# Attention output transposes moved from PSUM bank 5 to bank 7, with added waits around reused scratch buffers (`hf`, `kz`, the attention scratch)

A Trainium2 kernel in raw Bass, reviewed for correctness before it was run.

## The reference

~~~python
import math
import jax, jax.numpy as jnp
from jax import lax
import numpy as np
D_MODEL = 2048
BATCH = 1
SEQ = 256
DEPTH = 2
N_A_LAYERS = DEPTH // 2
N_B_LAYERS = DEPTH - N_A_LAYERS
SSM_EXPAND = 2
D_INNER = SSM_EXPAND * D_MODEL
SSM_HEADDIM = 64
N_SSM_HEADS = D_INNER // SSM_HEADDIM
N_SSM_GROUPS = 8
HEADS_PER_GROUP = N_SSM_HEADS // N_SSM_GROUPS
D_STATE = 128
CONV_W = 4
SSD_CHUNK = 128
GN = N_SSM_GROUPS * D_STATE
CONV_DIM = D_INNER + 2 * GN
D_IN_PROJ = D_INNER + CONV_DIM + N_SSM_HEADS
HEAD_DIM = 64
N_Q_HEADS = D_MODEL // HEAD_DIM
N_KV_HEADS = 8
Q_PER_KV = N_Q_HEADS // N_KV_HEADS
WINDOW = 128
KV_WIDTH = N_KV_HEADS * HEAD_DIM
ROPE_THETA = 10000.0
ATTN_SCALE = 1.0 / math.sqrt(HEAD_DIM)
D_FF = 4 * D_MODEL
DEEPNORM_ALPHA = (2.0 * DEPTH) ** 0.25
DEEPNORM_BETA = (8.0 * DEPTH) ** -0.25
LN_EPS = 1e-5
RMS_EPS = 1e-5
kernel_name = 'yoco_ssd_swa_sink_hybrid'
def _layernorm(x, g, b):
    xf = x.astype(jnp.float32)
    mu = jnp.mean(xf, axis=-1, keepdims=True)
    var = jnp.mean(jnp.square(xf - mu), axis=-1, keepdims=True)
    y = (xf - mu) * lax.rsqrt(var + LN_EPS) * g.astype(jnp.float32) + b.astype(jnp.float32)
    return y.astype(x.dtype)
def _ssd_chunked_scan(xs, dt, A, Bm, Cm):
    bsz, length = xs.shape[0], xs.shape[1]
    n_chunks = length // SSD_CHUNK
    def to_chunks(t):
        return jnp.moveaxis(t.reshape(bsz, n_chunks, SSD_CHUNK, *t.shape[2:]), 1, 0)
    xdt = xs.astype(jnp.float32) * dt[..., None]
    dA = dt * A
    causal = jnp.tril(jnp.ones((SSD_CHUNK, SSD_CHUNK), dtype=bool))
    def step(state, inp):
        xdt_c, dA_c, b_c, c_c = inp
        cs = jnp.cumsum(dA_c, axis=1)
        seg = cs[:, :, None] - cs[:, None, :]
        decay = jnp.exp(jnp.where(causal[None, :, :, None, None], seg, -jnp.inf))
        cb = jnp.einsum('bign,bjgn->bgij', c_c, b_c)
        y_intra = jnp.einsum('bgij,bijgh,bjghp->bighp', cb, decay, xdt_c)
        y_inter = jnp.einsum('bign,bghpn->bighp', c_c, state) * jnp.exp(cs)[..., None]
        to_end = jnp.exp(cs[:, -1:] - cs)
        new_state = (state * jnp.exp(cs[:, -1])[..., None, None]
                     + jnp.einsum('bjgn,bjgh,bjghp->bghpn', b_c, to_end, xdt_c))
        return new_state, y_intra + y_inter
    state0 = jnp.zeros((bsz, N_SSM_GROUPS, HEADS_PER_GROUP, SSM_HEADDIM, D_STATE), jnp.float32)
    _, y = lax.scan(step, state0, (to_chunks(xdt), to_chunks(dA),
                                   to_chunks(Bm.astype(jnp.float32)),
                                   to_chunks(Cm.astype(jnp.float32))))
    return jnp.moveaxis(y, 0, 1).reshape(bsz, length, N_SSM_GROUPS, HEADS_PER_GROUP, SSM_HEADDIM)
def _mamba2_mixer(h, w_in, conv_w, conv_b, dt_bias, A_log, D_skip, norm_w, w_out):
    bsz, length, _ = h.shape
    zxbcdt = h @ w_in
    z = zxbcdt[..., :D_INNER]
    xbc = zxbcdt[..., D_INNER:D_INNER + CONV_DIM]
    dt_raw = zxbcdt[..., D_INNER + CONV_DIM:]
    xbc = lax.conv_general_dilated(
        xbc, conv_w[:, None, :].astype(xbc.dtype), window_strides=(1,),
        padding=[(CONV_W - 1, 0)], dimension_numbers=('NWC', 'WIO', 'NWC'),
        feature_group_count=CONV_DIM)
    xbc = jax.nn.silu(xbc + conv_b)
    xs = xbc[..., :D_INNER].reshape(bsz, length, N_SSM_GROUPS, HEADS_PER_GROUP, SSM_HEADDIM)
    Bm = xbc[..., D_INNER:D_INNER + GN].reshape(bsz, length, N_SSM_GROUPS, D_STATE)
    Cm = xbc[..., D_INNER + GN:].reshape(bsz, length, N_SSM_GROUPS, D_STATE)
    dt = jax.nn.softplus(dt_raw.astype(jnp.float32) + dt_bias.astype(jnp.float32))
    dt = dt.reshape(bsz, length, N_SSM_GROUPS, HEADS_PER_GROUP)
    A = -jnp.exp(A_log.astype(jnp.float32)).reshape(N_SSM_GROUPS, HEADS_PER_GROUP)
    y = _ssd_chunked_scan(xs, dt, A, Bm, Cm)
    y = y + D_skip.astype(jnp.float32).reshape(N_SSM_GROUPS, HEADS_PER_GROUP)[..., None] * xs.astype(jnp.float32)
    y = y.reshape(bsz, length, D_INNER) * jax.nn.silu(z.astype(jnp.float32))
    yg = y.reshape(bsz, length, N_SSM_GROUPS, D_INNER // N_SSM_GROUPS)
    yg = yg * lax.rsqrt(jnp.mean(jnp.square(yg), axis=-1, keepdims=True) + RMS_EPS)
    y = yg.reshape(bsz, length, D_INNER) * norm_w.astype(jnp.float32)
    return y.astype(h.dtype) @ w_out
def _rope_tables(length):
    inv_freq = ROPE_THETA ** (-jnp.arange(0, HEAD_DIM, 2, dtype=jnp.float32) / HEAD_DIM)
    ang = jnp.arange(length, dtype=jnp.float32)[:, None] * inv_freq[None, :]
    return jnp.cos(ang), jnp.sin(ang)
def _rope(t, cos, sin):
    tf = t.astype(jnp.float32)
    t1, t2 = tf[..., :HEAD_DIM // 2], tf[..., HEAD_DIM // 2:]
    c, s = cos[None, :, None, :], sin[None, :, None, :]
    return jnp.concatenate([t1 * c - t2 * s, t2 * c + t1 * s], axis=-1).astype(t.dtype)
def _shared_kv(h, kv_w, cos, sin):
    bsz, length, _ = h.shape
    kv = h @ kv_w
    k = kv[..., :KV_WIDTH].reshape(bsz, length, N_KV_HEADS, HEAD_DIM)
    v = kv[..., KV_WIDTH:].reshape(bsz, length, N_KV_HEADS, HEAD_DIM)
    return _rope(k, cos, sin), v
def _swa_sink_attention(h, w_q, sinks, w_o, k, v, cos, sin):
    bsz, length, _ = h.shape
    n_blocks = length // WINDOW
    q = _rope((h @ w_q).reshape(bsz, length, N_Q_HEADS, HEAD_DIM), cos, sin)
    qb = jnp.moveaxis(q.reshape(bsz, n_blocks, WINDOW, N_KV_HEADS, Q_PER_KV, HEAD_DIM), 1, 0)
    def band(t):
        tp = jnp.pad(t, ((0, 0), (WINDOW, 0), (0, 0), (0, 0)))
        prev = tp[:, :length].reshape(bsz, n_blocks, WINDOW, N_KV_HEADS, HEAD_DIM)
        cur = t.reshape(bsz, n_blocks, WINDOW, N_KV_HEADS, HEAD_DIM)
        return jnp.moveaxis(jnp.concatenate([prev, cur], axis=2), 1, 0)
    kb, vb = band(k), band(v)
    qi = jnp.arange(WINDOW)[:, None]
    kc = jnp.arange(2 * WINDOW)[None, :]
    dist = qi + WINDOW - kc
    in_band = (dist >= 0) & (dist < WINDOW)
    sink = sinks.astype(jnp.float32).reshape(N_KV_HEADS, Q_PER_KV)[None, :, :, None, None]
    def one_block(args):
        q_blk, k_blk, v_blk, blk_idx = args
        s = jnp.einsum('bqkgd,bckd->bkgqc', q_blk, k_blk).astype(jnp.float32) * ATTN_SCALE
        valid = in_band & ((blk_idx > 0) | (kc >= WINDOW))
        s = jnp.where(valid, s, -jnp.inf)
        m = jnp.maximum(jnp.max(s, axis=-1, keepdims=True), sink)
        p = jnp.exp(s - m)
        w = p / (jnp.sum(p, axis=-1, keepdims=True) + jnp.exp(sink - m))
        return jnp.einsum('bkgqc,bckd->bqkgd', w.astype(v_blk.dtype), v_blk)
    o = lax.map(one_block, (qb, kb, vb, jnp.arange(n_blocks)))
    o = jnp.moveaxis(o, 0, 1).reshape(bsz, length, N_Q_HEADS * HEAD_DIM)
    return o @ w_o
def _sqrelu_mlp(h, w1, w2):
    return jnp.square(jax.nn.relu(h @ w1)) @ w2
def setup_inputs(seed: int = 0) -> dict:
    key = jax.random.key(seed)
    ks = jax.random.split(key, 20)
    f32 = jnp.float32
    nrm = lambda k, shape, scale: jax.random.normal(k, shape, f32) * scale
    x = jax.random.normal(ks[0], (BATCH, SEQ, D_MODEL), f32)
    a_w_in = nrm(ks[1], (N_A_LAYERS, D_MODEL, D_IN_PROJ), D_MODEL ** -0.5)
    a_conv_w = nrm(ks[2], (N_A_LAYERS, CONV_W, CONV_DIM), CONV_W ** -0.5)
    a_conv_b = nrm(ks[3], (N_A_LAYERS, CONV_DIM), 0.02)
    dt0 = jnp.exp(jax.random.uniform(ks[4], (N_A_LAYERS, N_SSM_HEADS), f32,
                                     math.log(1e-3), math.log(1e-1)))
    a_dt_bias = dt0 + jnp.log(-jnp.expm1(-dt0))
    a_A_log = jnp.log(jax.random.uniform(ks[5], (N_A_LAYERS, N_SSM_HEADS), f32, 1.0, 16.0))
    a_D = 1.0 + nrm(ks[6], (N_A_LAYERS, N_SSM_HEADS), 0.1)
    a_norm_w = 1.0 + nrm(ks[7], (N_A_LAYERS, D_INNER), 0.02)
    a_w_out = nrm(ks[8], (N_A_LAYERS, D_INNER, D_MODEL), DEEPNORM_BETA * D_INNER ** -0.5)
    kv_w = jnp.concatenate([
        nrm(ks[9], (D_MODEL, KV_WIDTH), D_MODEL ** -0.5),
        nrm(ks[10], (D_MODEL, KV_WIDTH), DEEPNORM_BETA * D_MODEL ** -0.5)], axis=1)
    b_w_q = nrm(ks[11], (N_B_LAYERS, D_MODEL, N_Q_HEADS * HEAD_DIM), D_MODEL ** -0.5)
    b_sinks = nrm(ks[12], (N_B_LAYERS, N_Q_HEADS), 0.5)
    b_w_o = nrm(ks[13], (N_B_LAYERS, N_Q_HEADS * HEAD_DIM, D_MODEL),
                DEEPNORM_BETA * (N_Q_HEADS * HEAD_DIM) ** -0.5)
    mlp_w1 = nrm(ks[14], (DEPTH, D_MODEL, D_FF), DEEPNORM_BETA * D_MODEL ** -0.5)
    mlp_w2 = nrm(ks[15], (DEPTH, D_FF, D_MODEL), DEEPNORM_BETA * D_FF ** -0.5)
    ln_g = 1.0 + nrm(ks[16], (DEPTH, 2, D_MODEL), 0.02)
    ln_b = nrm(ks[17], (DEPTH, 2, D_MODEL), 0.02)
    return {'x': x, 'a_w_in': a_w_in, 'a_conv_w': a_conv_w, 'a_conv_b': a_conv_b,
            'a_dt_bias': a_dt_bias, 'a_A_log': a_A_log, 'a_D': a_D, 'a_norm_w': a_norm_w,
            'a_w_out': a_w_out, 'kv_w': kv_w, 'b_w_q': b_w_q, 'b_sinks': b_sinks,
            'b_w_o': b_w_o, 'mlp_w1': mlp_w1, 'mlp_w2': mlp_w2, 'ln_g': ln_g, 'ln_b': ln_b}
def reference(x, a_w_in, a_conv_w, a_conv_b, a_dt_bias, a_A_log, a_D, a_norm_w, a_w_out,
              kv_w, b_w_q, b_sinks, b_w_o, mlp_w1, mlp_w2, ln_g, ln_b):
    length = x.shape[1]
    cos, sin = _rope_tables(length)
    h = x
    k_shared, v_shared = None, None
    for layer in range(DEPTH):
        if layer < N_A_LAYERS:
            mix = _mamba2_mixer(h, a_w_in[layer], a_conv_w[layer], a_conv_b[layer],
                                a_dt_bias[layer], a_A_log[layer], a_D[layer],
                                a_norm_w[layer], a_w_out[layer])
        else:
            if layer == N_A_LAYERS:
                k_shared, v_shared = _shared_kv(h, kv_w, cos, sin)
            j = layer - N_A_LAYERS
            mix = _swa_sink_attention(h, b_w_q[j], b_sinks[j], b_w_o[j],
                                      k_shared, v_shared, cos, sin)
        h = _layernorm(DEEPNORM_ALPHA * h + mix, ln_g[layer, 0], ln_b[layer, 0])
        h = _layernorm(DEEPNORM_ALPHA * h + _sqrelu_mlp(h, mlp_w1[layer], mlp_w2[layer]),
                       ln_g[layer, 1], ln_b[layer, 1])
    return h
_drawn_inputs = setup_inputs
def setup_inputs(seed=0):
    import zlib
    import numpy as np
    out = dict(_drawn_inputs(seed))
    spreads = {}
    factors = {'a_conv_b': 6.149, 'a_norm_w': 23.728, 'b_sinks': 29.712}
    for name, (base, spread) in spreads.items():
        noise = np.random.default_rng([zlib.crc32(name.encode()), seed]).standard_normal(out[name].shape)
        drawn = base * np.exp(spread * noise) if base else spread * noise
        out[name] = __import__('jax').numpy.asarray(drawn.astype(out[name].dtype))
    for name, factor in factors.items():
        out[name] = (out[name] * factor).astype(out[name].dtype)
    return out
~~~

## The kernel before

This version failed with a data race:

~~~text
RaceCondition: Single-core race (core 0)
WRITE(hf_106) without proper synchronization with prior op READ(hf_106) which is DVE instruction #761, but this WRITE is only synchronized with DVE instructions through #756.
Prior Instruction I-17807 : DVE TensorTensor wait:S[act_hi]>=17 out=[dt.float32r@actA_52_set+256:[[8192, 128], [512, 4], [1, 128]]] in=[dt.float32@hf_106_set:[[1024, 128], [1, 512]], dt.float32@actA_52_set:[[8192, 128], [512, 4], [1, 128]]] op=AluOpType.subtract  update:S[act_split]++1
Current Instruction I-17809 : DVE TensorScalarPtr wait:S[full5]>=27 out=[dt.float32@hf_106_set:[[1024, 128], [1, 128]]] in=[dt.float32@ps_set+2560:[[4096, 128], [1, 128]], dt.float32@lng_67_set+4:[[64, 128], [1, 1]], dt.float32@lnb_68_set+4:[[64, 128], [1, 1]]] op0=AluOpType.mult reverse0=False op1=AluOpType.add reverse1=False apply_transpose=False is_tensor_scalar_addr=False is_scalar_tensor_tensor=False is_tensor_tensor_scan=False negate_second_output=False 
~~~

Parts that the change does not touch are left out, as marked.

~~~python
from contextlib import ExitStack, contextmanager
import numpy as np
import concourse.bass as bass
from concourse import mybir
F32 = mybir.dt.float32
F32R = mybir.dt.float32r
ACT = mybir.ActivationFunctionType
ALU = mybir.AluOpType
AX = mybir.AxisListType
P = 128
T = 256
NH = T // P
D = 2048
KT = D // P
DI = 4096
NG = 8
GH = 8
HD = 64
GW = GH * HD
DS = 128
NHD = NG * GH
FF = 8192
KV = 8
QB = 4
WIN = 128
BLK = 512
ALPHA = float((2.0 * 2) ** 0.25)
EPS = 1e-5
SCALE = HD ** -0.5
NEG = -1.0e30
COL_Z, COL_XS, COL_B, COL_C, COL_DT = 0, DI, 2 * DI, 2 * DI + NG * DS, 2 * DI + 2 * NG * DS
CH = 1024
RAW = 4
RING = 8
LEAD = 6
GROUP_CHUNKS = 20
SLAB_CHUNKS = 32
K_ID, K_TRI, K_STRI, K_SMASK, K_AMASK, K_SEL, K_COS, K_SIN, K_END = 0, 128, 256, 384, 512, 768, 832, 896, 960
# ... lines 39 to 74 left out
def build(nc, t, out, stop_after=None):
    sems = {}
    def semaphore(name, step=1):
        sems[name] = (nc.alloc_semaphore(name), step)
    for s in range(RAW):
        semaphore(f"loaded{s}", 16)
    for name in """w_hi w_lo w_used act_hi act_split dve_step act_step pool_step
                   cross xh th zt xT sel xdt m_ready y_ready y_sq rstd yn yT_done
                   nab uexp dt_ready cs_sb cshl mv hn hfull res_ready
                   kv_tok q_tok nm es o_split fsq final0 final1""".split():
        semaphore(name)
    for name in "consts vectors xin xagain bcast gb out".split():
        semaphore(name, 16)
    for b in range(8):
        semaphore(f"full{b}")
        semaphore(f"free{b}")
# ... lines 91 to 101 left out
    y_at = at[0]
    actB = place("actB", [P, KT, 2, T], F32R)
    yT = place("yT", [P, DI // P, T], F32, y_at)
    res_at = at[0]
# ... lines 106 to 179 left out
    vtok = place("vtok", [P, NH, BLK], F32, sel_at)
    otok = put("otok", [P, BLK])
    put = region(scr, scr + 2 * D * 4)
    pb = put("pb", [P, 4, T])
    pT = put("pT", [P, 8, P])
    qT = put("qT", [P, 4, T])
    ps = nc.alloc_psum_tensor("ps", [P, 8, BLK], F32)
# ... lines 187 to 211 left out
    with block:
        @block.sync
        def _(e):
            C = Counts(e, sems)
# ... lines 216 to 261 left out
        def _(e):
            C = Counts(e, sems)
            def emptied(b):
                C[f"free{b}"].now()
            def fill(b, counted=True):
                emptied(b)
                C[f"free{b}"].n += counted
            def chunk():
                s = C["w_lo"].n % RING
                C["w_lo"].next()
                return s
            def row_tile(b, act, ready=()):
                if 0 in ready:
                    C["act_split"].next(2)
                fill(b)
                for h in range(2):
                    s = chunk()
                    for k in range(8):
                        kt = 8 * h + k
                        if kt and kt in ready:
                            C["act_split"].next(2)
                        w = slice(k * P, (k + 1) * P)
                        e.matmul(ps[:, b, :].rearrange("p (a n) -> p a n", a=2), whi[:, s, w], act[:, kt, :, :],
# ... lines 285 to 288 left out
            def column_chunk_products(b0, act, c, ready=0):
                if ready:
                    C["act_split"].next(ready)
                s = chunk()
                for k in range(2):
# ... lines 294 to 302 left out
            def column_block(b0, act, ready=None, after=None):
                if (ready or {}).get(0, 0) == 4:
                    C["act_split"].next(4)
                    ready = {4: 4}
                fill(b0)
# ... lines 308 to 312 left out
            def slab(act, ready=None, after=None):
                for nb in range(4):
                    column_block(2 * (nb % 2), act, ready if nb == 0 else None, after if nb == 0 else None)
            def transposes(b, tiles, counted=True):
                fill(b, counted)
                for i, x in enumerate(tiles):
                    last = e.transpose(ps[:, b, i * P:(i + 1) * P], x, ident[:, :])
                C[f"full{b}"].up(last)
# ... lines 321 to 333 left out
            for g in range(4):
                for h in range(NH):
                    transposes((2 + 2 * g + h) % 8, [xin[:, h, (4 * g + i) * P:(4 * g + i + 1) * P] for i in range(4)],
                               counted=False)
            s = chunk()
            C["act_split"].next(2)
            for h in range(NH):
                fill(2 + h)
            for kt in range(KT):
                if kt % 4 == 0 and kt:
                    C["act_split"].next(2)
                for h in range(NH):
                    tk = slice(h * P, (h + 1) * P)
# ... lines 347 to 352 left out
            def dt_sums():
# ... lines 354 to 359 left out
                fill(5)
                C["full5"].up(e.matmul(ps[:, 5, 0:NHD], kst[:, K_STRI:K_STRI + P], dv[:, 11, 0:NHD],
                                       start=True, stop=True))
            def cs_transposes():
# ... lines 364 to 412 left out
                    transposes(4 + c, [xdt[:, c, i * P:(i + 1) * P] for i in range(4)])
            def group(par, prev=None, first=False):
                pieces = {}
                if prev is not None:
                    pieces = {0: lambda: s1(prev), 1: s2, 2: s3, 3: s4, 4: lambda: s5(prev)}
                if first:
                    pieces = {0: dt_sums, 2: cs_transposes}
                for i in range(6):
                    row_tile(i % 2, actA)
                    if i in pieces:
                        pieces[i]()
                    if i == 0:
                        C["xT"].n += 6
                column_block(2, actA, after={3: [s67]} if prev is not None else None)
            group(0, first=True)
            before = C.state()
            group(1, 0)
            with C.loop(3, before, 2):
                group(0, 1)
                group(1, 0)
            s1(1)
            slab(actA, ready={0: 1, 2: 1, 4: 1, 6: 1},
                 after={0: [s2], 1: [s3], 3: [s4], 5: [lambda: s5(1)], 7: [s67]})
            slab(act1, ready={0: 1, 2: 1, 4: 1, 6: 1})
            def norm_transposes():
                C["hn"].next()
                for g in range(4):
                    for h in range(NH):
                        transposes(g + 4 * (1 - h), [res[:, h, (4 * g + i) * P:(4 * g + i + 1) * P] for i in range(4)],
                                   counted=False)
            def mlp_slab(first):
                for i in range(16):
                    row_tile(4 + i % 2, actA, ready=(0, 4, 8, 12) if first and i == 0 else ())
                slab(actB, ready={c: 2 for c in range(8)})
            def mlp():
                norm_transposes()
                before = C.state()
                mlp_slab(True)
                before["act_split"] += 8
                with C.loop(2, before, 1):
                    mlp_slab(False)
                mlp_slab(False)
            mlp()
            if stop_after == "mlp0":
                return
            norm_transposes()
            column_block(0, actA, ready={0: 4, 4: 4})
            def k_transposes():
                C["kv_tok"].next()
                for h in range(NH):
                    transposes(6 + h, [qtok[:, h, i * P:(i + 1) * P] for i in range(4)])
            def q_transposes():
                C["q_tok"].next()
                for h in range(NH):
                    transposes(6 + h, [qtok[:, h, i * P:(i + 1) * P] for i in range(4)])
            def scores(b, c, j):
                kv = 2 * b + j
                if c == 0:
                    fill(4)
                    e.matmul(ps[:, 4, :].rearrange("p (h n) -> p h n", h=4), ident_r[:, :],
                             amask_r[:, 1, :].unsqueeze(1).broadcast_to([P, 4, P]), start=True, stop=False)
                    for i in range(4):
                        last = e.matmul(ps[:, 4, i * P:(i + 1) * P], qT[:, i, 0:P], kz[:, kv, 0:P],
                                        start=False, stop=(i == 3))
                    C["full4"].up(last)
                    return
                C["o_split"].now()
                for half in range(2):
                    fill(4 + half)
                    e.matmul(ps[:, 4 + half, :].rearrange("p (h n) -> p h n", h=2), ident_r[:, :],
                             amask_r[:, :, :].rearrange("p a n -> p (a n)").unsqueeze(1).broadcast_to([P, 2, 2 * P]),
                             start=True, stop=False)
                    for i in range(2):
                        last = e.matmul(ps[:, 4 + half, i * T:(i + 1) * T], qT[:, 2 * half + i, P:T], kz[:, kv, :],
                                        start=False, stop=(i == 1))
                    C[f"full{4 + half}"].up(last)
            def p_transposes(c):
                C["es"].next()
                if c == 0:
                    transposes(6, [pb[:, i, 0:P] for i in range(4)])
                else:
                    for half in range(2):
                        transposes(6 + half, [pb[:, 2 * half + i // 2, (i % 2) * P:(i % 2 + 1) * P] for i in range(4)])
            def values(b, c, j):
                kv = 2 * b + j
                if c:
                    emptied(7)
                fill(6)
                for i in range(4):
                    for kc in range(1 + c):
                        last = e.matmul(ps[:, 6, i * HD:(i + 1) * HD], pT[:, (1 + c) * i + kc, :],
                                        vtok[:, kc, kv * HD:(kv + 1) * HD], start=(kc == 0), stop=(kc == c))
                C["full6"].up(last)
            def o_transposes():
                emptied(6)
                C["o_split"].now()
                C["o_split"].n += 1
                transposes(5, [otok[:, i * P:(i + 1) * P] for i in range(4)], counted=False)
            UNITS = [(0, 0), (0, 1), (1, 0), (1, 1)]
            def attention(b, between):
                between = list(between)
                def go(k):
                    for f in between[:k]:
                        f()
                    del between[:k]
                q_transposes()
                go(1)
                emptied(6)
                emptied(7)
                scores(b, *UNITS[0])
                go(1)
                for u, (c, j) in enumerate(UNITS):
                    p_transposes(c)
                    if u < 3:
                        scores(b, *UNITS[u + 1])
                    go(1)
                    values(b, c, j)
                    if j == 1:
                        go(1)
                        o_transposes()
                go(8)
            column_block(2, actA, after={3: [k_transposes]})
            column_block(0, actA)
            for b in range(QB):
                b0 = 2 * ((b + 1) % 2)
                if b < QB - 1:
                    fill(b0)
                    fill(b0 + 1)
                    attention(b, [lambda c=c: column_chunk_products(b0, actA, c) for c in range(8)])
                else:
                    C["o_split"].now()
                    fill(0)
                    fill(1)
                    attention(b, [lambda c=c: column_chunk_products(0, actB, c) for c in range(6)])
                    C["o_split"].now()
                    for c in (6, 7):
                        column_chunk_products(0, actB, c)
            for nb in range(1, 4):
                column_block(2 * (nb % 2), actB)
            if stop_after == "attn":
                return
            mlp()
        @block.scalar
        def _(e):
            C = Counts(e, sems)
            C["w_used"].n = -1
            def split_weights():
                i = C["w_hi"].n
                if i < TOTAL:
                    s, r = i % RING, i % RAW
                    C[f"loaded{r}"].next()
# ... lines 564 to 569 left out
            def products():
                C["w_used"].now()
            def hi(dst, src):
                C["act_hi"].up(e.activation(dst, src, ACT.Copy))
            def tiles(b):
                return ps[:, b, :].rearrange("p (t n) -> p t n", n=P)
            for h in range(NH):
# ... lines 577 to 595 left out
            for g in range(4):
                for h in range(NH):
                    b = (2 + 2 * g + h) % 8
                    C[f"full{b}"].next()
                    hi(actA[:, 4 * g:4 * g + 4, 0, h * P:(h + 1) * P], tiles(b))
                if g == 0:
                    for _ in range(LEAD):
# ... lines 603 to 606 left out
            def dt_decays():
                C["cs_sb"].next()
                e.activation(ecs[:, :], dv[:, 9, NHD:2 * NHD], ACT.Exp)
                C["full5"].next()
                C["free5"].up(e.activation(te[:, :], ps[:, 5, 0:NHD], ACT.Exp))
            def dt_cs2():
# ... lines 613 to 637 left out
            def square(c):
                C["y_ready"].next()
                C["y_sq"].up(e.activation(em[:, c, 0:GW], yb[:, c, :], ACT.Square, accum_out=ss[:, c:c + 1]))
                if c:
                    C["full6"].n += 1
                    C["full7"].n += 1
            def scale_y():
                C["rstd"].next()
# ... lines 646 to 704 left out
            def split_y(lo_half):
                act = act1 if lo_half else actA
                for g in range(4):
                    hi(act[:, 4 * g:4 * g + 4, 0, :], yT[:, 16 * lo_half + 4 * g:16 * lo_half + 4 * g + 4, :])
            step()
            z_tanh()
# ... lines 711 to 730 left out
            def norm_hi():
                for g in range(4):
                    for h in range(NH):
                        C["hfull"].next()
                        hi(actA[:, 4 * g:4 * g + 4, 0, h * P:(h + 1) * P],
                           hf[:, (2 * g + h) % 2, :].rearrange("p (t n) -> p t n", n=P))
            def f_hi(i):
                C["fsq"].next()
                hi(actB[:, i, 0, :], fsq[:, i % 2, :])
            def mlp_slab():
                for i in range(SLAB_CHUNKS):
# ... lines 742 to 758 left out
                mlp_slab()
            mlp()
            if stop_after == "mlp0":
                return
            norm_hi()
            print("ACT FULLS", {b: C[f"full{b}"].n for b in FULLS})
            for b, k in FULLS.items():
                C[f"full{b}"].n = k
            def kz_out():
                for h in range(NH):
                    C[f"full{6 + h}"].next()
                    for j in range(2):
                        rows = slice(j * HD, (j + 1) * HD)
                        last = e.activation(kz[rows, :, h * P:(h + 1) * P].rearrange("p (t j) n -> p t j n", j=2)[:, :, j, :],
                                            tiles(6 + h)[rows, :, :], ACT.Copy)
                    C[f"free{6 + h}"].up(last)
            def qT_out():
                for h in range(NH):
                    C[f"full{6 + h}"].next()
                    C[f"free{6 + h}"].up(e.activation(qT[:, :, h * P:(h + 1) * P], tiles(6 + h), ACT.Copy))
            def exps(c):
                C["nm"].next()
                for i in range(4):
                    b = 4 + (i // 2 if c else 0)
                    if c and i % 2 == 0 or i == 0:
                        C[f"full{b}"].next()
                    w = T if c else P
                    k = (i % 2) * T if c else i * P
                    ins = e.activation(pb[:, i, 0:w], ps[:, b, k:k + w], ACT.Exp, bias=nm[:, i:i + 1], scale=SCALE,
                                       accum_out=rs[:, i:i + 1])
                    if c and i % 2 or i == 3:
                        C[f"free{b}"].up(ins)
                C["es"].up(e.activation(es[:, :], sb_[:, :], ACT.Exp))
            def pT_out():
                C["full6"].next()
                C["free6"].up(e.activation(pT[:, 0:4, :], tiles(6), ACT.Copy))
            def attention(b, k=8):
                steps = iter(range(k))
                def go(n=1):
                    for _ in range(n):
                        if next(steps, None) is not None:
                            step()
                go()
                qT_out()
                go()
                for c, j in ((0, 0), (0, 1), (1, 0), (1, 1)):
                    exps(c)
                    pT_out()
                    if c:
                        C["full7"].n += 1
                    go()
                    C["full6"].n += 1
                    if j:
                        C["full5"].next()
                        hi(actB[:, 4 * b:4 * b + 4, 0, c * P:(c + 1) * P], tiles(5))
                        go()
                go(8)
            for i in range(8):
                step()
            for i in range(8):
                step()
                if i == 3:
                    kz_out()
            for i in range(8):
                step()
            for b in range(QB):
                attention(b)
            for i in range(SLAB_CHUNKS - 8):
                step()
            if stop_after == "attn":
                return
            mlp()
        @block.vector
        def _(e):
            C = Counts(e, sems)
            C["w_used"].n = -1
            def split_weights():
                i = C["w_lo"].n
                if i < TOTAL:
                    s, r = i % RING, i % RAW
                    C["w_hi"].next()
                    C["w_lo"].up(e.tensor_tensor(wlo[:, s, :], raw[:, r, :], whi[:, s, :].bitcast(F32), ALU.subtract))
            def step():
                C["w_used"].n += 1
                split_weights()
            def products():
                C["w_used"].now()
            def lo(dst, src, hi_part, name="act_split"):
                C["act_hi"].next()
                C[name].up(e.tensor_tensor(dst, src, hi_part.bitcast(F32), ALU.subtract))
            def link(ins):
                C["dve_step"].up(ins)
                C["dve_step"].now()
            def tiles(b):
                return ps[:, b, :].rearrange("p (t n) -> p t n", n=P)
            def heads(x, n=GH):
                return x.rearrange("p (h d) -> p h d", h=n)
            def per_head(x, g):
                return x[:, bass.ds(g * GH, GH)].unsqueeze(2).broadcast_to([P, GH, HD])
            C["consts"].next()
            link(e.tensor_copy(ident[:, :], kst[:, K_ID:K_ID + P]))
            e.tensor_copy(cosb[:, :, :].rearrange("p c n -> p (c n)"), kst[:, K_COS:K_COS + 64])
            e.tensor_copy(sinb[:, :, :].rearrange("p c n -> p (c n)"), kst[:, K_SIN:K_SIN + 64])
            e.memset(xpad[:, :, 0:3], 0.0)
            C["full0"].next()
            cwv = cw[:, :].rearrange("p (g s k) -> p g s k", g=NG, s=6)
            for k in range(5):
                src = ps[:, 0, k * 48:(k + 1) * 48]
                e.tensor_scalar(cwv[:, :, 2:6, k], src[:, 0:32].rearrange("p (g s) -> p g s", s=4), 0.5, None, ALU.mult)
                e.tensor_scalar(cwv[:, :, 0, k], src[:, 32:40], 0.5, None, ALU.mult)
                e.tensor_scalar(cwv[:, :, 1, k], src[:, 40:48], 0.5, None, ALU.mult)
            C["free0"].up(e.tensor_copy(nw[:, :], ps[:, 0, 240:272]))
            C["full1"].next()
            e.tensor_copy(lng[:, :, :].rearrange("p a t -> p (a t)"), ps[:, 1, 0:64])
            C["free1"].up(e.tensor_copy(lnb[:, :, :].rearrange("p a t -> p (a t)"), ps[:, 1, 64:128]))
            for g in range(4):
                for h in range(NH):
                    b = (2 + 2 * g + h) % 8
                    C[f"full{b}"].next()
                    tk = slice(h * P, (h + 1) * P)
                    lo(actA[:, 4 * g:4 * g + 4, 1, tk], tiles(b), actA[:, 4 * g:4 * g + 4, 0, tk])
                if g == 0:
                    for _ in range(LEAD):
# ... lines 882 to 908 left out
            def dt_sums():
# ... lines 910 to 917 left out
                C["free5"].n += 1
                C["full5"].n += 1
                C["free6"].n += 1
                C["full6"].n += 1
# ... lines 922 to 949 left out
            def d23(c):
                C["free7"].next()
                C["free6"].next(1 if c else 2)
                C["full7"].n += 1
                C["full6"].n += 1 if c else 2
                x = em[:, c, :].rearrange("p (h n) -> p h n", h=GH)
# ... lines 956 to 958 left out
            def d4():
                C["full5"].next()
                C["free5"].up(e.tensor_tensor(yb[:, 0, :], ps[:, 5, :], xD[:, 0, :], ALU.add))
                C["free5"].now()
# ... lines 963 to 965 left out
            def d5(g):
# ... lines 967 to 969 left out
                link(e.tensor_tensor(xde[:, :], xde[:, :], xD[:, 1, :], ALU.add))
                C["full7"].next()
                C["free7"].up(e.tensor_tensor(yb[:, 1, :], ps[:, 7, :], xde[:, :], ALU.add))
                C["free7"].now()
                gate(1)
            def d8(c, g):
                C[f"full{4 + c}"].next()
                C[f"free{4 + c}"].up(e.tensor_tensor(
                    yT[:, bass.ds(4 * g, 4), c * P:(c + 1) * P], tiles(4 + c),
                    nw[:, bass.ds(4 * g, 4)].unsqueeze(2).broadcast_to([P, 4, P]), ALU.mult))
            def group(g, par, carry, ssd, first=False):
# ... lines 981 to 1040 left out
            def split_y(half):
                act = act1 if half else actA
                for g in range(4):
                    lo(act[:, 4 * g:4 * g + 4, 1, :], yT[:, 16 * half + 4 * g:16 * half + 4 * g + 4, :],
                       act[:, 4 * g:4 * g + 4, 0, :])
            def add_block(nb, stats=False):
# ... lines 1047 to 1055 left out
            def after_products(f):
                C["w_used"].n += 1
                f()
                C["w_used"].n -= 1
            g7 = NG - 1
            step()
            silu(5, 1)
            split_y(0)
            z_out()
            d1(0, g7)
            d1(1, g7)
            step()
            d23(0)
            step()
            d23(1)
            step()
            step()
            d4()
            step()
            d5(g7)
            step()
            step()
            d8(0, g7)
            d8(1, g7)
            C["yT_done"].up(e.memset(small[:, 95:96], 0.0))
            step()
            split_y(1)
            C["res_ready"].next()
            for i in range(8, 2 * SLAB_CHUNKS):
                if i > 8:
                    step()
                if i % 8 == 0:
                    add_block(i // 8 % 4 + (-1 if i // 8 % 4 else 3), stats=i > SLAB_CHUNKS)
            after_products(lambda: add_block(3, stats=True))
            def norm(l, last=False):
                for h in range(NH):
                    C["dve_step"].now()
                    C["mv"].up(e.bn_aggr(mvb[:, h, :], bst[:, h, :]))
                C["rstd"].next()
                C["mv"].now()
                for h in range(NH):
                    ins = e.tensor_scalar(res[:, h, :], res[:, h, :], mvb[:, h, 0:1], rstd[:, h:h + 1],
                                          ALU.subtract, ALU.mult)
                    if last:
                        C["hn"].up(ins)
                if not last:
                    C["hn"].up(ins)
                if last:
                    return
                def affine(k):
                    g, h = k // 2, k % 2
                    b = g + 4 * (1 - h)
                    C[f"full{b}"].next()
                    for i in range(4):
                        kt = 4 * g + i
                        ins = e.tensor_scalar(hf[:, k % 2, i * P:(i + 1) * P], ps[:, b, i * P:(i + 1) * P],
                                              lng[:, l, kt:kt + 1], lnb[:, l, kt:kt + 1], ALU.mult, ALU.add)
                    C["hfull"].up(ins)
                def rest(k):
                    g, h = k // 2, k % 2
                    tk = slice(h * P, (h + 1) * P)
                    lo(actA[:, 4 * g:4 * g + 4, 1, tk], hf[:, k % 2, :].rearrange("p (t n) -> p t n", n=P),
                       actA[:, 4 * g:4 * g + 4, 0, tk])
                affine(0)
                for k in range(1, 8):
                    affine(k)
                    rest(k - 1)
                rest(7)
            def relu2(i):
                b = 4 + i % 2
                C["cross"].next()
                C[f"free{b}"].up(e.tensor_tensor(fb[:, i % 2, :], ps[:, b, 0:T], mcross[:, i % 2, :], ALU.add))
                C[f"free{b}"].now()
                C["fsq"].up(e.scalar_tensor_tensor(fsq[:, i % 2, :], fb[:, i % 2, :], 0.0, fb[:, i % 2, :],
                                                   ALU.max, ALU.mult))
            def f_lo(i):
                lo(actB[:, i, 1, :], fsq[:, i % 2, :], actB[:, i, 0, :])
            def mlp_slab(stats=False, first=False):
                for i in range(SLAB_CHUNKS):
                    step()
                    if i and i % 2 == 0:
                        relu2(i // 2 - 1)
                    if i > 1 and i % 2:
                        f_lo(i // 2 - 1)
                for i in range(SLAB_CHUNKS):
                    step()
                    if i == 0:
                        relu2(15)
                    if i == 1:
                        f_lo(15)
                    if i == 8 and first:
                        C["res_ready"].next()
                    if i and i % 8 == 0:
                        add_block(i // 8 - 1, stats)
                after_products(lambda: add_block(3, stats))
            def mlp():
                before = C.state()
                mlp_slab(first=True)
                before["res_ready"] += 1
                with C.loop(2, before, 1):
                    mlp_slab()
                mlp_slab(stats=True)
            C["rstd"].n += NG
            norm(0)
            mlp()
            if stop_after == "mlp0":
                norm(1, last=True)
# ... lines 1163 to 1193 left out
            def q_rope(b0):
                for h, a, xa, xb, op in rope(b0):
                    for j in range(2):
                        o = qtok[:, h, :].rearrange("p (t j a d) -> p t j a d", j=2, a=2, d=32)[:, :, j, a, :]
                        ins = e.tensor_tensor(o, xa[:, 4 * j:4 * j + 4, a, :], xb[:, 4 * j:4 * j + 4, a, :], op)
                        if not (h == 1 and a == 1 and j == 1):
                            C["dve_step"].up(ins)
                C["q_tok"].up(ins)
            def maxima(b, c, j):
                for k in range(1 + c):
                    C[f"full{4 + k}"].next()
                w = T if c else P
                src = ps[:, 4:5 + c, :].rearrange("p a (h n) -> p (a h) n", n=w)
                link(e.tensor_reduce(mx, src, AX.X, ALU.max))
                sk = sink[:, 8 * b + 4 * j:8 * b + 4 * j + 4]
                link(e.scalar_tensor_tensor(mm_, mx, SCALE, sk, ALU.mult, ALU.max))
                e.tensor_tensor(sb_, sk, mm_, ALU.subtract)
                C["nm"].up(e.tensor_scalar(nm, mm_, -1.0, None, ALU.mult))
            def sums():
                C["es"].next()
                link(e.tensor_tensor(den, rs, es, ALU.add))
                C["dve_step"].up(e.reciprocal(rinv, den))
            def output(b, c, j):
                C["full6"].next(2)
                C["dve_step"].now()
                C["free6"].up(e.tensor_tensor(
                    otok[:, j * T:(j + 1) * T].rearrange("p (h d) -> p h d", d=HD),
                    ps[:, 6, 0:T].rearrange("p (h d) -> p h d", d=HD),
                    rinv.unsqueeze(2).broadcast_to([P, 4, HD]), ALU.mult))
            def pT_out():
                C["full7"].next()
                C["free7"].up(e.tensor_copy(pT[:, 4:8, :], tiles(7)))
            UNITS = [(0, 0), (0, 1), (1, 0), (1, 1)]
            def attention(b, k=8):
                steps = iter(range(k))
                def go(n=1):
                    for _ in range(n):
                        if next(steps, None) is not None:
                            step()
                go()
                C["full6"].n += 1
                C["full7"].n += 1
                go()
                maxima(b, *UNITS[0])
                for u, (c, j) in enumerate(UNITS):
                    sums()
                    if u < 3:
                        maxima(b, *UNITS[u + 1])
                    if c:
                        pT_out()
                    go()
                    output(b, c, j)
                    if j:
                        C["full5"].next()
                        lo(actB[:, 4 * b:4 * b + 4, 1, c * P:(c + 1) * P], tiles(5),
                           actB[:, 4 * b:4 * b + 4, 0, c * P:(c + 1) * P], "o_split")
                        go()
                go(8)
            for i in range(8):
                step()
                if i == 0:
                    e.memset(kz[:, :, :].rearrange("p a n -> p (a n)"), 0.0)
            for i in range(8):
                step()
                if i == 0:
                    k_rope()
            C["full6"].n += 1
            C["full7"].n += 1
            for i in range(8):
                step()
                if i == 0:
                    products()
                    for h in range(NH):
                        C[f"free{2 + h}"].up(e.tensor_copy(vtok[:, h, :], ps[:, 2 + h, :]))
            for b in range(QB):
                step_first = True
                C["w_used"].n += 1
                q_rope(2 * (b % 2))
                C["w_used"].n -= 1
                attention(b)
            C["free4"].n += 16
            C["free5"].n += 8
            C["res_ready"].next()
            for i in range(8, SLAB_CHUNKS):
                step()
                if i % 8 == 0:
                    add_block(i // 8 - 1, True)
            after_products(lambda: add_block(3, True))
            if stop_after == "attn":
                norm(2, last=True)
                C["final0"].up(e.tensor_copy(small[:, 95:96], small[:, 94:95]))
                C["final1"].up(e.tensor_copy(small[:, 95:96], small[:, 94:95]))
                return
            norm(2)
            mlp()
            norm(3, last=True)
            C["gb"].n = 8
            C["gb"].now()
            C["hn"].now()
            C["dve_step"].up(e.tensor_tensor(res[:, 0, :], res[:, 0, :], gb[:, 0, :], ALU.mult))
            C["dve_step"].now()
            C["final0"].up(e.tensor_tensor(res[:, 0, :], res[:, 0, :], gb[:, 1, :], ALU.add))
        @block.gpsimd
        def _(e):
            C = Counts(e, sems)
            def link(ins):
                C["pool_step"].up(ins)
                C["pool_step"].now()
            def select(g):
                C["sel"].up(e.tensor_copy(sel8[:, :, :], sel2[:, bass.ds(g * GH, GH)].unsqueeze(2)
                                          .broadcast_to([P, GH, P])))
            def rsqrt():
                link(e.tensor_tensor(rstd, var, mhalf, ALU.pow))
                link(e.tensor_tensor(nrt, rstd, rstd, ALU.mult))
# ... lines 1308 to 1340 left out
            C["xagain"].now()
            C["res_ready"].up(e.tensor_scalar(res[:, :, :].rearrange("p c n -> p (c n)"),
                                              res[:, :, :].rearrange("p c n -> p (c n)"), ALPHA, 0.0, ALU.mult, ALU.add))
            def gains(l, scale=True):
# ... lines 1345 to 1350 left out
            def residual(splits):
                C["act_split"].n = splits
                C["act_split"].now()
                for h in range(NH):
                    link(e.tensor_tensor(res[:, h, :], res[:, h, :], gb[:, 0, :], ALU.mult))
                    ins = e.tensor_tensor(res[:, h, :], res[:, h, :], gb[:, 1, :], ALU.add)
                    if h == 0:
                        link(ins)
                C["res_ready"].up(ins)
            norm_rstd()
            C["w_used"].n = 1 + NG * GROUP_CHUNKS + 2 * SLAB_CHUNKS
# ... lines 1362 to 1364 left out
            if stop_after == "mlp0":
                norm_rstd()
                return
            C["res_ready"].now()
            gains(1)
            norm_rstd()
            residual(8 + 8 + 8 + 64 + 8)
            norm_rstd()
            C["o_split"].n = 8
            C["o_split"].now()
            if stop_after == "attn":
                return
            gains(2)
            residual(8 + 8 + 8 + 64 + 8 + 8)
            C["res_ready"].now()
            gains(3, scale=False)
            norm_rstd()
# ... lines 1382 to 1386 left out
FULLS = {4: 28, 5: 28, 6: 36, 7: 27}
TOTAL = 1 + NG * GROUP_CHUNKS + 2 * SLAB_CHUNKS + 8 * 2 * SLAB_CHUNKS + 16 + 32 + 32
# ... lines 1389 to 1404 left out
_INS = ["x", "a_w_in", "a_conv_w", "a_conv_b", "a_dt_bias", "a_A_log", "a_D", "a_norm_w", "a_w_out", "kv_w",
        "b_w_q", "b_sinks", "b_w_o", "mlp_w1", "mlp_w2", "ln_g", "ln_b"]
STOP = None
def kernel(**inputs):
# ... lines 1409 to 1412 left out
    for name in _INS:
        a = np.ascontiguousarray(inputs[name])
        arrays[f"in_{name}"] = a
        ap[name] = nc.dram_tensor(f"in_{name}", a.shape, mybir.dt.from_np(a.dtype), kind="ExternalInput").ap()
    arrays["in_consts"] = constants()
    consts = nc.dram_tensor("in_consts", (P, K_END), F32, kind="ExternalInput").ap()
    out = nc.dram_tensor("out_0", (1, T, D), F32, kind="ExternalOutput").ap()
# ... lines 1420 to 1428 left out
~~~

## The change

The change orders the second write of each half of `hf` in the layer norm behind the split that reads it. It also moves the transposes of the attention output out of bank 5, which the second block's scores use, into bank 7. That bank's reuse is now guarded by `o_split` waits before the query and probability transposes, and the scalar and vector engines count `full7` in place of `full5`. The scalar engine waits for the third `res_ready` before it writes attention scratch, and the clearing of `kz` waits for the last norm split.

~~~diff
--- before.py
+++ after.py
@@ -462,8 +462,9 @@
                 for h in range(NH):
                     transposes(6 + h, [qtok[:, h, i * P:(i + 1) * P] for i in range(4)])
             def q_transposes():
                 C["q_tok"].next()
+                C["o_split"].now()
                 for h in range(NH):
                     transposes(6 + h, [qtok[:, h, i * P:(i + 1) * P] for i in range(4)])
             def scores(b, c, j):
                 kv = 2 * b + j
@@ -475,9 +476,8 @@
                         last = e.matmul(ps[:, 4, i * P:(i + 1) * P], qT[:, i, 0:P], kz[:, kv, 0:P],
                                         start=False, stop=(i == 3))
                     C["full4"].up(last)
                     return
-                C["o_split"].now()
                 for half in range(2):
                     fill(4 + half)
                     e.matmul(ps[:, 4 + half, :].rearrange("p (h n) -> p h n", h=2), ident_r[:, :],
                              amask_r[:, :, :].rearrange("p a n -> p (a n)").unsqueeze(1).broadcast_to([P, 2, 2 * P]),
@@ -490,8 +490,9 @@
                 C["es"].next()
                 if c == 0:
                     transposes(6, [pb[:, i, 0:P] for i in range(4)])
                 else:
+                    C["o_split"].now()
                     for half in range(2):
                         transposes(6 + half, [pb[:, 2 * half + i // 2, (i % 2) * P:(i % 2 + 1) * P] for i in range(4)])
             def values(b, c, j):
                 kv = 2 * b + j
@@ -504,11 +505,10 @@
                                         vtok[:, kc, kv * HD:(kv + 1) * HD], start=(kc == 0), stop=(kc == c))
                 C["full6"].up(last)
             def o_transposes():
                 emptied(6)
-                C["o_split"].now()
                 C["o_split"].n += 1
-                transposes(5, [otok[:, i * P:(i + 1) * P] for i in range(4)], counted=False)
+                transposes(7, [otok[:, i * P:(i + 1) * P] for i in range(4)], counted=False)
             UNITS = [(0, 0), (0, 1), (1, 0), (1, 1)]
             def attention(b, between):
                 between = list(between)
                 def go(k):
@@ -808,10 +808,10 @@
                         C["full7"].n += 1
                     go()
                     C["full6"].n += 1
                     if j:
-                        C["full5"].next()
-                        hi(actB[:, 4 * b:4 * b + 4, 0, c * P:(c + 1) * P], tiles(5))
+                        C["full7"].next()
+                        hi(actB[:, 4 * b:4 * b + 4, 0, c * P:(c + 1) * P], tiles(7))
                         go()
                 go(8)
             for i in range(8):
                 step()
@@ -820,8 +820,9 @@
                 if i == 3:
                     kz_out()
             for i in range(8):
                 step()
+            C["res_ready"].next(3)
             for b in range(QB):
                 attention(b)
             for i in range(SLAB_CHUNKS - 8):
                 step()
@@ -1105,8 +1106,10 @@
                 def affine(k):
                     g, h = k // 2, k % 2
                     b = g + 4 * (1 - h)
                     C[f"full{b}"].next()
+                    if k > 1:
+                        C["act_split"].now()
                     for i in range(4):
                         kt = 4 * g + i
                         ins = e.tensor_scalar(hf[:, k % 2, i * P:(i + 1) * P], ps[:, b, i * P:(i + 1) * P],
                                               lng[:, l, kt:kt + 1], lnb[:, l, kt:kt + 1], ALU.mult, ALU.add)
@@ -1243,16 +1246,17 @@
                         pT_out()
                     go()
                     output(b, c, j)
                     if j:
-                        C["full5"].next()
-                        lo(actB[:, 4 * b:4 * b + 4, 1, c * P:(c + 1) * P], tiles(5),
+                        C["full7"].next()
+                        lo(actB[:, 4 * b:4 * b + 4, 1, c * P:(c + 1) * P], tiles(7),
                            actB[:, 4 * b:4 * b + 4, 0, c * P:(c + 1) * P], "o_split")
                         go()
                 go(8)
             for i in range(8):
                 step()
-                if i == 0:
+                if i == 2:
+                    C["act_split"].now()
                     e.memset(kz[:, :, :].rearrange("p a n -> p (a n)"), 0.0)
             for i in range(8):
                 step()
                 if i == 0:
~~~

## The check

The check is the build for the chip, then a run in the instruction-level simulator with its race detector on. The run must end, and the outputs must be finite and agree with the reference within bounds. The ways it can end:

A. it passes
B. a data race: two accesses to the same memory (SBUF, PSUM or DRAM) that nothing orders, a PSUM bank conflict among them
C. a semaphore race: a wait that different increments can meet, or an increment or clear that is not ordered with a wait and can change what the wait sees
D. deadlock or hang: instructions wait on each other for ever, whether the build finds the cycle, the simulator stops, or the run times out
E. NaN or inf turns up in an output or on the way
F. wrong values: finite, but they differ from the reference by more than the check allows
G. a read of memory that was never written or still holds another tile's data, or an access out of bounds
H. the build refuses the kernel: no space, an operand or instruction that the hardware rules do not allow, or a check of the builder such as low-precision accumulation
I. the chip stops the program with an error

## The review, before the run

`Counts` is not shown. From its use, `next` advances and waits, `now` waits, and `up` increments.

**`hf`, the reported race.** The order is affine(0), affine(1), rest(0), affine(2), and so on. Before affine(k), k > 1, the newest `act_split` is rest(k-2), the reader of `hf[k%2]`. `C["act_split"].now()` waits for it. rest(k-2) itself waited for `act_hi`, so ScalarE's read is covered too. The wait is on an earlier instruction of the same queue, so it adds no cycle. Safe.

**Bank 7, one attention call.**
- The PE fills are q, o (c=0), p (u=2), p (u=3), o (c=1), so `full7` rises by 5.
- DVE counts `n += 1`, next, `pT_out`, `pT_out`, next: 5 in the same order.
- ACT counts `qT_out`, next, `n += 1` twice, next: 5.
- Start values: `FULLS[7]` = 27 fits x 1, three per group over 8 groups, and two norms. After k and q, both readers wait for 30 for the first o, and PE gives 30.
- `free7` has three counted fills (q, p, p) and three ups (ACT one, DVE two). The o fill is uncounted, so its reuse needs `o_split`. `p_transposes` (c=1), `q_transposes` and the line after the last attention all wait for it.
- DVE `lo` follows ACT `hi` through `act_hi`, so the two never read the bank together.

**Banks 4 and 5.** The wait dropped from `scores` guarded only o in bank 5. Now bank 5 holds scores alone: two fills per call, freed by `exps`. `FULLS[5]` = 28 agrees with the logged `full5>=27` at the first norm plus one. `free4 += 16` and `free5 += 8` still match 4 and 2 per call.

**Deadlock at u=1.** PE runs p, scores(1,0), a chunk, values, a chunk, o. The o fill needs `free7` from `qT_out`, already given, and `free6` from `output(0,1)`. ACT reaches `hi` before exps(1,0). DVE has finished maxima(1,0) and output before it waits for o. PE's u=2 wait on `o_split` needs only those. No cycle. For b=3, ACT's first step after the call waits for a chunk that PE issues after `o_split` 8; both `hi` and `lo` precede that step.

**`res_ready.next(3)` on ACT.** The ups are the initial scaling, the first norm's residual (in an omitted part) and `residual(96)`. The third needs `act_split` 8+8+8+64+8 = 96, all produced before ACT arrives. The fourth would hang, but no shown ACT code waits on this semaphore earlier. The wait orders writes of `qT`, `pb` and `pT` behind the residual, if they share space with `gb`. DVE's half of `pT` follows through `es` and `full7`. Pool's `o_split` 8 orders `gains(2)` after the last PE reads.

**`kz`.** The memset waits for rest(7). `kz_out` follows through k_rope, `kv_tok` and `full6`.

**Scratch reuse.**
- `pb`: `exps(u+1)` waits `nm`, which follows scores issued after p(u).
- `pT`: rewritten after `full6` of p(u+1), behind values(u) in PE order.
- `rs`, `es`, `rinv`, `sb_`: held by `link`, `es` and `nm`.
- `otok`: rewritten after DVE's `full7` wait.

**PSUM accumulation.** In bank 6 each head's group closes before the next start clears the written bits, as the Trainium skill's page "PSUM — Partial Sum Buffer" requires. The mask matmul covers all 512 columns before scores accumulate.

**Numerics.** Head order, sink slices and scaling match the reference. The row maximum includes the sink, so exponents stay at or below zero.

**Least trust.** The literals in `FULLS` and the omitted memory map and rope code deserve it. The earlier run stopped at the first norm, so it tells nothing of these later phases. `FULLS[6]` = 36 and `FULLS[4]` = 28 are plausible but only partly derivable here.

Chances: A 0.57, B 0.17, C 0.03, D 0.08, E 0.02, F 0.09, G 0.02, H 0.01, I 0.01.

Forecast: A

## The result

The version passed the check.

## Why

The version passed. The earlier run shows only how the old one failed in the first layer norm, so it decides the `hf` question. The later places rest on counting and on this pass.

**`hf`.** The logged writer reads `ps_set+2560`, which is bank 5 (5 x 512), and `lng_67_set+4`, which is `kt` 4. With `b = g + 4 * (1 - h)` that is g = 1, h = 0, so k = 2, writing `hf` half 0. The logged reader is the split for k = 0. DVE issues affine(0), affine(1), rest(0), affine(2), and nothing waited for that split, although both run on one engine. Now `if k > 1:` / `C["act_split"].now()` waits for rest(k-2), the newest increment and the last reader of that half. ScalarE's read is covered too, because `lo` first takes `C["act_hi"].next()`. A test of `k > 2` would leave the reported pair open.

**Banks 5 and 7.** With o in bank 5, the order at u = 1 was unsound by count (not run).
- PE issues scores(1,0), which raises `full5`, and only then `o_transposes`.
- ScalarE takes `C["full5"].next()` for o before `exps(1)`. The scores fill satisfies that wait, so it would read scores as o.
- PE then stands at the o fill, after scores(1,0), needing the `free5` that `exps(1)` gives at its end. ScalarE stands inside `exps(1)`, needing one more `full5`, which only the o fill would give. Neither can move.

With o in bank 7 the fills per attention call run q, o, p, p, o. ScalarE takes `full7` as wait, wait, `n += 1` twice, wait. DVE takes `n += 1`, wait, two in `pT_out`, wait. Both give five in that order. The o fill is uncounted in `free7`, so the reuse of the bank after it is held by `o_split`: `q_transposes` waits for 2b, the c = 1 `p_transposes` for 2b + 1, and the line after the last attention for 8. Without the wait in `p_transposes`, PE could overwrite o in bank 7 while `lo` still reads it; `hi` comes before the `es` of `exps(1)` in ScalarE's order, and PE already waits for that `es`.

**Attention scratch.** `C["res_ready"].next(3)` holds ScalarE until `residual(8 + 8 + 8 + 64 + 8)` ends, which needs 96 increments of `act_split`: input, `split_y`, norm, 4 x 16 in the MLP, norm. `put = region(scr, scr + 2 * D * 4)` has the size of two rows of `D` floats, as `gb` has, which suggests shared space. Waiting for a fourth increment would hang: the next one in Pool's code order is `residual` after `o_split` 8, which attention must produce.

**`kz`.** `C["act_split"].now()` before the memset waits for rest(7). `kz_out` comes after it through `k_rope`, `kv_tok` and `full6`.

**Not settled.** The placement of `gb`, `kz` and `hf` is in omitted lines, so no shown run tells whether the `res_ready` and `kz` waits were needed. The literals in `FULLS` are confirmed only by the pass. How close the outputs came to the allowed error is not shown.

## On a chip

No chip run is shown. The Trainium skill's page "PSUM — Partial Sum Buffer" says two engines on one bank and quadrant at once raise an error and corrupt data, reads against reads included, so on a chip bank 7 depends on the same `full7`, `free7`, `act_hi` and `o_split` waits. The page "ScalarE: Activation LUTs" gives measured `exp` errors of up to 165 ULP over inputs in [1,2), and nothing shown tells whether the simulator's `Exp` matches that.

## The review in hindsight

The forecast of A was right, at 0.57. Two steps decided it: matching the newest `act_split` before affine(k) to rest(k-2), and listing the five bank-7 fills in order for PE, ScalarE and DVE. The `free7` count and its uncounted o fill then explained why `o_split` had to move.

One thing was left thin. The review noted that bank 5 now holds scores alone, but did not work out the old order, in which scores(1,0) fills bank 5 before o and ScalarE wants them the other way round. That count shows why the old arrangement could not work, and is a stronger argument than matching totals.

The caution over `FULLS` was fair: those literals cannot be fully derived from the printed lines. The remark that `FULLS[5]` agrees with the logged 27 plus one assumes that no MLP row tile raises `full5`, which the omitted end of `row_tile` would have to confirm.

## What to carry to other kernels

When one PSUM bank serves two purposes, write down the producer's fill order and each consumer's wait order side by side; equal totals are not enough, since a wait can be met by the wrong fill. When a fill is left out of the "free" count, find the other semaphore that guards every later fill of that bank. As the logged failure shows, the race detector can also demand an explicit wait when an engine overwrites a buffer that its own earlier instruction reads, so check both halves of a double buffer at the second trip.
